# A change to a kernel

A Trainium2 kernel in raw Bass. Each change is traced through the code before it is run; then its result is given, and at the end why.

## The inputs

From the reference program:

~~~python
D_MODEL = 1024
BATCH = 1
SEQ = 256
DEPTH = 1
PLE_DIM = 256
MOBA_HEADS = 8
MOBA_HEAD_DIM = D_MODEL // 16
MOBA_WIDTH = MOBA_HEADS * MOBA_HEAD_DIM
MOBA_BLOCK = 256
MOBA_TOPK = 3
MOBA_Q_CHUNK = 64
RET_HEADS = 4
RET_HEAD_DIM = D_MODEL // 8
RET_WIDTH = RET_HEADS * RET_HEAD_DIM
RET_CHUNK = 256
MIX_WIDTH = MOBA_WIDTH + RET_WIDTH
IN_PROJ_WIDTH = 3 * MOBA_WIDTH + 4 * RET_WIDTH
SEQ_PAD_MULTIPLE = 256
D_FF = 2816
CONV_WIDTH = 3
RMS_EPS = 1e-6
GN_EPS = 1e-5
CHUNK = 64
EPS = 1e-6
ROPE_THETA = 10000.0
A_HEADS = 8
A_DK = 64
A_DV = 64
CONV_K = 4
B_HEADS = 8
B_KV_HEADS = 2
B_HD = 64
IDX_HEADS = 8
IDX_HD = 64
TOPK_MAX = 256
N_GROUPS = 4
EXPERTS_PER_GROUP = 4
N_EXPERTS = N_GROUPS * EXPERTS_PER_GROUP
TOPK_IN_GROUP = 2
D_EXPERT = 256
A_QK_W = A_HEADS * A_DK
A_V_W = A_HEADS * A_DV
B_Q_W = B_HEADS * B_HD
B_KV_W = B_KV_HEADS * B_HD
CONV_W = 2 * A_QK_W + A_V_W
D_IN = sum(n for _, n in IN_SPLITS)
_drawn_inputs = setup_inputs
def setup_inputs(seed=0):
    out = dict(first_inputs(seed))
    for name, value in second_inputs(seed + 1).items():
        if name != "x":
            out[name + "_2"] = value
    return out
def setup_inputs(seed=0):
    import zlib
    import numpy as np
    out = dict(_drawn_inputs(seed))
    spreads = {}
    factors = {'ret_norm': 3.156,
     'conv_b': 2.995,
     'ple_norm': 20.898,
     'b_gate_2': 8.0,
     'a_norm_g_2': 13.444,
     'b_router_group_2': 40.295,
     'b_router_expert_2': 20.314,
     'final_norm_g_2': 8.005,
     'norm2_g_2': 3.646}
    for name, (base, spread) in spreads.items():
        noise = np.random.default_rng([zlib.crc32(name.encode()), seed]).standard_normal(out[name].shape)
        drawn = base * np.exp(spread * noise) if base else spread * noise
        out[name] = jnp.asarray(drawn.astype(out[name].dtype))
    for name, factor in factors.items():
        out[name] = (out[name] * factor).astype(out[name].dtype)
    return out
~~~

## The kernel

This version passes the check below. Parts that the changes do not touch are left out, as marked.

~~~python
from contextlib import ExitStack
import numpy as np
import concourse.bass as bass
from concourse import mybir
from concourse.alu_op_type import AluOpType as ALU
F32 = mybir.dt.float32
F32R = mybir.dt.float32r
I32 = mybir.dt.int32
ACT = mybir.ActivationFunctionType
AX_X = mybir.AxisListType.X
P = 128
S = 256
NT = S // P
D = 1024
KD = D // P
HD = 64
HEADS = 8
# ... lines 18 to 20 left out
PLE_CHUNKS = 256 // P
CHUNK = 64
# ... lines 23 to 25 left out
RING = 6
# ... lines 27 to 40 left out
B_AZ = B_PLE_GATE + 2
B_IQ = B_AZ + 1
# ... lines 43 to 45 left out
B_GATES = B_AQ + 3
B_PROJ = B_GATES + 4
# ... lines 48 to 51 left out
N_HALVES = 2 * N_BLOCKS
# ... lines 53 to 78 left out
def weight_stream(a):
# ... lines 80 to 102 left out
    at = 0
# ... lines 104 to 127 left out
    for q, w in enumerate(qs):
        out[q // 2, :, (q % 2) * QUARTER:(q % 2 + 1) * QUARTER] = w
    small = np.concatenate([col["small"], col["i_w"]], axis=1)
    router = np.concatenate([a["w_router_group_2"][0], a["w_router_expert_2"][0]], axis=1)
# ... lines 132 to 138 stand in the diff
def delta_slots():
    first, second = [("decay", 0), ("begin", 0)], [("decay", 1), ("begin", 1)]
    first += [(stage, 0) for stage in STAGES]
    second += [(stage, 1) for stage in STAGES]
    for at, step in ((3, ("new", 0)), (5, ("old", 1)), (7, ("new", 1))):
        second.insert(at, step)
    return first + second + [("old", 2), ("new", 2), ("old", 3), ("new", 3)]
def delta_count(table, slots):
    short = sum(step in slots for step in (("old", 3), ("new", 3)))
    return sum(table[kind] for kind, _ in slots) - (short if table is DELTA_VECTOR else 0)
NORMED = (3,)
ROOT_ROWS = (0, 1, 4,)
ATTENTION = 1536 + 4096 + 2 * KD * S
TILE_NORMS = (3,)
# ... lines 153 to 159 stand in the diff
    at, out = 0, {}
    for name, n in sizes:
        out[name] = slice(at, at + n)
# ... lines 163 to 168 left out
CON, CON_N = columns(("ident", P), ("rotate", P), ("head_sum", P), ("tri", P), ("upper", P), ("tri_c", CHUNK),
                     ("upper_c", CHUNK), ("near_c", CHUNK), ("near_tc", CHUNK), ("far_c", CHUNK), ("ident_c", CHUNK), ("key_limit", P), ("chunk_ones", P), ("prior", N_EXPERTS), ("dist", S), ("decay", RET_HEADS * S))
CON_KEPT = CON["dist"].start
# ... lines 172 to 183 left out
def vector_columns(a):
# ... lines 185 to 187 left out
    for name, src in (("attn_norm", a["attn_norm"][0]), ("ffn_norm", a["ffn_norm"][0]), ("ple_norm", a["ple_norm"][0]),
                      ("norm1", a["norm1_g_2"][0]), ("norm2", a["norm2_g_2"][0]), ("ret_norm", a["ret_norm"][0]),
                      ("conv_b", a["conv_b"][0]), ("b_gate", a["b_gate_2"][0])):
# ... lines 191 to 196 left out
    half = HD // 2
# ... lines 198 to 200 left out
def shape_constants():
# ... lines 202 to 208 left out
    decay = np.where(lag[None] >= 0, np.exp(log_g[:, None, None] * np.maximum(lag, 0)[None]), 0.0) * P ** -0.5
# ... lines 210 to 233 left out
def program(nc, weights, smalls, x_in, p_in, vec_in, rows, con_in, slot_in, sel_in, pos_in, out):
    ctx = ExitStack()
    with ctx:
        made = {}
        def sem(name):
            if name not in made:
                made[name] = ctx.enter_context(nc.semaphore(name))
            return made[name]
# ... lines 242 to 246 left out
        h_at = nc.sbuf_base
        h_hi = sb("h_hi", KD * S, F32R)
# ... lines 249 to 254 stand in the diff
        sm_lo = sb("sm_lo", KD * 44, F32R)
        h_hi, h_lo, g_hi, g_lo = (x[:, :].rearrange("p (k s) -> p k s", s=S) for x in (h_hi, h_lo, g_hi, g_lo))
# ... lines 257 to 259 left out
        tok_at = nc.sbuf_base
# ... lines 261 to 264 left out
        con = sb("con", CON_KEPT)
        stat = sb("stat", 160)
        work_at = nc.sbuf_base
        work = sb("work", ARENA)
        def carve(at, *sizes):
            got = []
            for n in sizes:
                got.append(work[:, at:at + n])
                at += n
            assert at <= ARENA, at
            return got
        roots = stat[:, 64:96].rearrange("p (t n) -> p t n", t=NT)
        agg = stat[:, 112:128].rearrange("p (g s) -> p g s", s=2)
        bank = [ctx.enter_context(nc.psum_tensor(f"bank{i}", [P, 512], F32)) for i in range(8)]
# ... lines 279 to 288 left out
        dist, decay = con1[:, 0:S], con1[:, S:]
# ... lines 290 to 296 left out
        gain_squares = carve(1536, NT * D)[0].rearrange("p (t n) -> p t n", t=NT)
        cos, sin = carve(ARENA - 512, S, S)
        (angle, turns) = carve(ARENA - 1024, S, S)
        (aq, ak, av, az, gates) = carve(1536, 1024, 1024, 1024, 1024, 2 * KD * S)
        aq, ak, av, gates = (a.rearrange("p (f s) -> p f s", s=S) for a in (aq, ak, av, gates))
        az = az.rearrange("p (t n) -> p t n", t=NT)
        (bq, iq, bk, ik, bv, _, index, masks) = carve(
            ATTENTION, 1024, 1024, 512, S, S, 2048, NT * S, NT * S)
        (ik_bv,) = carve(ATTENTION + 2560, 512)
        bq, iq, bk, ik = (a.rearrange("p (f s) -> p f s", s=S) for a in (bq, iq, bk, ik))
        bv = bv.rearrange("p (t n) -> p t n", t=NT)
        index, masks = (a.rearrange("p (t n) -> p t n", t=NT) for a in (index, masks))
        silu_tanh = carve(ATTENTION + 6144, 1024)[0].rearrange("p (b n) -> p b n", b=2)
        squares = carve(ATTENTION + 3072, 2048)[0].rearrange("p (b n) -> p b n", b=4)
        roots_wide = carve(ATTENTION + 3072, 2048)[0].rearrange("p (t n) -> p t n", t=NT)
        def half_stream(t, g):
            got = {}
            for name, at, c in (("near", 0, CHUNK), ("near_t", 256, CHUNK), ("square", 512, CHUNK), ("pair", 768, P),
                                ("far", 1280, CHUNK), ("qk_t", 1536, CHUNK), ("m_both", 0, P), ("u", 0, CHUNK)):
                (x,) = carve(ATTENTION + 1792 * (2 * t + g) + at, 4 * c)
# ... lines 317 to 319 left out
        r_sb = [carve(at, 1024)[0].rearrange("p (h c) -> p h c", c=P) for at in (ATTENTION + 7168, 0)]
        k_dec = [carve(at, 512)[0].rearrange("p (h c) -> p h c", c=HD) for at in (ATTENTION + 8448, 1024)]
        (state,) = carve(ATTENTION + 8192, S)
        v_new, o_tmp = (carve(ATTENTION + 7168 + 512 * i, 512)[0].rearrange("p (g n) -> p g n", g=2) for i in range(2))
# ... lines 324 to 329 stand in the diff
        def rounded(name, of, at, cols):
            return nc.alloc_sbuf_tensor_at(name, [P, cols], F32R, offset=of + 4 * at)[:, :]
        slot_hi, slot_lo = (rounded(f"slot_{n}", work_at, i * TILES * D, TILES * D) for i, n in enumerate(("hi", "lo")))
# ... lines 333 to 337 left out
        spare = nc.alloc_sbuf_tensor_at("spare", [P, 4 * QUARTER], F32, offset=h_at)
# ... lines 339 to 342 left out
        def slot_raw(h):
            r = h % SLOT_RING
            if r < RING // 2:
                half = (N_HALVES + r) % (RING // 2)
# ... lines 347 to 367 left out
        (beta, beta_root, beta_half, decay_g, index_w, soft_a, soft_b) = (
            sb(n, NT * HEADS)[:, :].rearrange("p (t h) -> p t h", t=NT)
            for n in ("beta", "beta_root", "beta_half", "decay_g", "index_w", "soft_a", "soft_b"))
# ... lines 371 to 373 left out
        exp_g = sb("exp_g", NT * 24)[:, :].rearrange("p (t n) -> p t n", t=NT)
# ... lines 375 to 379 left out
        logits, keys, first, second, masked = (routes(64 * i, NT * n) for i, n in enumerate((20, 16, 16, 16, 16)))
        group_one, group_exp, second_exp = routes(320, 8), routes(328, 8), route[:, 336:338]
        group_max, group_sum, best_key, top, top2, w_first, w_second = (route[:, 340 + 2 * i:342 + 2 * i] for i in range(7))
# ... lines 383 to 390 stand in the diff
        block = ctx.enter_context(nc.Block())
        def ring(q):
            return slice(q % RING * QUARTER, (q % RING + 1) * QUARTER)
# ... lines 394 to 396 left out
        def _(sp):
            for t in range(NT):
                sp.dma_start(x3[:, t, :], x_in[t * P:(t + 1) * P, :]).then_inc(sem("x_loaded"), 16)
            def load_half(half, slot):
                src = weights[bass.ds(half, 1), :, :].rearrange("a p n -> (a p) n")
# ... lines 402 to 409 left out
            for half in range(N_HALVES - N_HALVES % 3, N_HALVES):
                sp.wait_ge(sem("lo_done"), 2 * half - 4)
                load_half(half, half % 3)
            for h in range(SLOT_HALVES):
# ... lines 414 to 434 left out
                src = weights[bass.ds(at, 1), :, :].rearrange("a p n -> (a p) n")
                sp.dma_start(slot_raw(h), src).then_inc(sem(f"slot_loaded{h % SLOT_RING}"), 16)
# ... lines 437 to 453 left out
        def _(act_e):
            for dst, src in ((ident, con_in[:, CON["ident"]]), (vec[:, :], vec_in)):
                act_e.dma_start(dst, src).then_inc(sem("first_constants"), 16)
            def load_constants():
                for dst, src in ((con[:, P:CON_KEPT], con_in[:, P:CON_KEPT]), (con1, con_in[:, CON_KEPT:]),
                                 (small_raw[:, :], smalls), (p_raw, p_in)):
                    act_e.dma_start(dst, src).then_inc(sem("constants_loaded"), 16)
# ... lines 461 to 542 left out
            def mix_hi(k, n, gain=None):
                act_e.wait_ge(sem("mix_turned"), n // 2 + 1)
                src = bank[4 + k // 2][:, (k % 2) * S:(k % 2 + 1) * S]
# ... lines 546 to 620 left out
            def gained_squares(c, t):
                act_e.wait_ge(sem("gained"), NT * c + t + 1)
                of = slice(c * 512, (c + 1) * 512)
                nc.scalar.activation(gain_squares[:, t, of], ple3[:, t, of], ACT.Square, scale=D ** -0.5,
                                     accum_out=tile_stat[:, t, 2 + c:3 + c]).then_inc(sem("tile_squares"), 1)
            def plain_squares(c, t):
                of = slice(c * 512, (c + 1) * 512)
# ... lines 628 to 676 left out
            def silu2(n, src):
                for i in range(2):
                    u = 28 + n
                    act_e.wait_ge(sem(f"pair_free{u % 2}"), 2 * (u // 2) + i + 1)
                    if n:
                        act_e.wait_ge(sem("silu_done"), 2 * (n - 1) + i + 1)
                    nc.scalar.activation(silu_tanh[:, i, :], src[:, 2 * i:2 * i + 2, :], ACT.Tanh, scale=0.5)\
                        .then_inc(sem("silu_tanh_ready"), 1)
            def index_relu(x):
                for odd in range(2):
                    act_e.wait_ge(sem("index_scores"), 2 * x + odd + 1)
                    nc.scalar.activation(bank[4 + odd][:, :], bank[4 + odd][:, :], ACT.Relu).then_inc(sem("index_relu"), 1)
# ... lines 689 to 701 left out
            def delta_stage(n, stage, t, g):
                d, first = delta[t][g], 4 + 2 * g
                def copy(dst, src):
                    nc.scalar.copy(dst, src).then_inc(sem(f"delta_scalar{g}"), 1)
                if DELTA_SCALAR[stage]:
                    act_e.wait_ge(sem(f"delta_ready{g}"), n + 1)
# ... lines 708 to 713 left out
                elif stage == "far":
                    copy(d["pair"], bank_part(first + 1, 0, P))
                elif stage == "solve":
                    own = slice(HD * g, HD * g + HD)
                    copy(w_t[t][own, :, :], bank_part(first, 0, P)[own, :, :])
            def delta_step(n, kind, t):
                if kind == "decay":
                    for g in range(2):
                        act_e.wait_ge(sem(f"delta_ready{g}"), n + 1)
                    for g in range(2):
# ... lines 724 to 734 stand in the diff
            def root():
                act_e.wait_ge(sem("square_sums"), 1)
                act_e.wait_ge(sem("constants_made"), 3)
                sums = bank[4][:, 0:32].rearrange("p (t n) -> p t n", t=NT)
                for i in range(2):
                    of = slice(8 * i, 8 * i + 8)
                    nc.scalar.activation(roots[:, :, of], sums[:, :, of], ACT.Sqrt, scale=(float(HD), 1.0)[i],
                                         bias=root_bias[:, i:i + 1]).then_inc(sem("rooted"), 1)
                act_e.wait_ge(sem("small_made"), 2)
                nc.scalar.activation(beta_root[:, :, :], beta[:, :, :], ACT.Sqrt).then_inc(sem("rooted"), 1)
            for q in range(4 * B_IQ, 4 * B_WOUT2):
                tick = q - 4 * B_IQ
                if tick == 2:
                    act_e.wait_ge(sem("constants_loaded"), 16 * N_CONSTANT_LOADS)
                    act_e.wait_ge(sem("small_made"), 1)
                    nc.scalar.activation(beta[:, :, :], small_tok[:, :, 0:8], ACT.Tanh, scale=0.5)
                    nc.scalar.activation(rate[:, :], row[:, ROW["a_log"]], ACT.Exp)
# ... lines 752 to 757 stand in the diff
                    store(B_KV, 26, (bk[:, :, :], ik_bv))
                if tick == 12:
                    store(B_BQ, 27, (bq[:, 0:2, :], bq[:, 2:4, :]))
# ... lines 761 to 771 stand in the diff
                for n in (2 * pairs - 2, 2 * pairs - 1):
                    if 0 <= n < HEADS:
                        p_turned_copy(HEADS + n)
                for n in (2 * pairs, 2 * pairs + 1):
                    if 0 <= n < HEADS:
                        exp(HEADS + n)
                delta_slot(2 * tick, delta_step)
                hi(q + LEAD)
                delta_slot(2 * tick + 1, delta_step)
                if tick in (12, 13, 14):
                    index_relu(tick - 12)
# ... lines 783 to 794 stand in the diff
                        mix_hi(k, 4 + k)
                if tick >= 28 and tick % 4 == 0 and tick < 44:
                    gate_tanh((tick - 28) // 4)
                if q >= 4 * (B_PROJ + 1) + 1:
                    merged_hi(q - 4 * (B_PROJ + 1) - 1)
# ... lines 800 to 820 left out
            nc.scalar.activation(group_exp, group_exp, ACT.Exp).then_inc(sem("choice_exp"), 1)
            act_e.wait_ge(sem("choice_in_ready"), 2)
            nc.scalar.activation(second_exp, second_exp, ACT.Exp).then_inc(sem("choice_exp"), 1)
# ... lines 824 to 874 left out
            for c in range(2):
                for t in range(NT):
                    act_e.wait_ge(sem("x_summed"), 8 + NT * c + t + 1)
                    of = slice(c * 512, (c + 1) * 512)
# ... lines 879 to 888 left out
        def _(pe):
            mm = nc.tensor.matmul
# ... lines 891 to 915 left out
            def feature_project(b, u, beside=lambda f: None, norm=None, middle=lambda f: None):
                await_pair(u)
                for f in range(4):
                    beside(f)
                    q = 4 * b + f
                    feature_quarter(q, q, pair(u)[f // 2][:, f % 2 * S:(f % 2 + 1) * S], norm=None if f else norm,
                                    middle=lambda: middle(f))
# ... lines 923 to 991 left out
            def scores(n, q3, k3, kf):
# ... lines 993 to 999 left out
            def turn_p(n):
                p = moba_p[:, n % 2 * 384:(n % 2 + 1) * 384]
                pe.wait_ge(sem("p_ready"), 2 * n + 2)
                if n >= 2:
                    pe.wait_ge(sem("head_stored"), 2 * (n - 1))
# ... lines 1005 to 1015 left out
            def ret_scores(h):
                if h == 0:
                    pe.wait_ge(sem("negated_ready"), 2 * HEADS)
# ... lines 1019 to 1022 left out
                mm(s[:, S:384], rk[:, h, P:S], rq[:, h, P:S], start=True, stop=True).then_inc(sem("ret_scores"), 1)
            def ret_out(h):
                s = ret_s[:, h % 2 * 384:(h % 2 + 1) * 384]
                o = bank[6 + h // 2][:, h % 2 * S:(h % 2 + 1) * S]
                if h == 0:
                    pe.wait_ge(sem("head_stored"), 2 * HEADS)
# ... lines 1029 to 1033 left out
                mm(o[:, P:S], s[:, S:384], rv[:, 1, e], start=False, stop=True).then_inc(sem("ret_out"), 1)
# ... lines 1035 to 1071 left out
            def mix_turn(k0):
                for k in range(k0, k0 + 4):
                    for t in range(NT):
                        ins = nc.tensor.transpose(bank[4 + k // 2][:, k % 2 * S + t * P:k % 2 * S + (t + 1) * P],
                                                  tok3[:, t, k * P:(k + 1) * P], ident)
                    if k % 2:
                        ins.then_inc(sem("mix_turned"), 1)
# ... lines 1079 to 1083 left out
            for n, (c, f) in enumerate(WOUT_ORDER):
# ... lines 1085 to 1089 left out
                pe.wait_ge(sem("mix_lo_done"), 2 * f + 2)
# ... lines 1091 to 1185 left out
            def rotate(r):
                src = (iq[:, 0:2, :], iq[:, 2:4, :], ik[:, 0:1, :], bk[:, :, :], bq[:, 0:2, :], bq[:, 2:4, :])[r]
# ... lines 1188 to 1195 left out
            def index_scores(x):
# ... lines 1197 to 1200 left out
                for odd in (0, 1):
                    if x:
                        pe.wait_ge(sem("index_added"), ((0, 0), (4, 8), (10, 12))[x][odd])
# ... lines 1204 to 1208 left out
            def kv_project(b, u):
# ... lines 1210 to 1214 left out
                second_beside(4 * (b - B_IQ) + 3)
# ... lines 1216 to 1219 left out
                        ins = three(pair(u)[1][:, S + t * P:S + (t + 1) * P], [x[:, k, :] for x in w],
                                    [x[:, k, t * P:(t + 1) * P] for x in (h_hi, h_lo)], k == 0, k == KD - 1, False)
                ins.then_inc(sem("quarter_done"), 1)
# ... lines 1223 to 1228 stand in the diff
                for n in (2 * pairs - 4, 2 * pairs - 3):
                    if 0 <= n < HEADS:
                        head_out(HEADS + n, bv, HD * (n // 4))
                if pairs == 0:
                    pe.wait_ge(sem("masks_ready"), NT)
                    pe.wait_ge(sem("rope_added"), 12)
                for n in (2 * pairs, 2 * pairs + 1):
                    if 0 <= n < HEADS:
                        scores(HEADS + n, bq, bk, lambda f: f // 2)
# ... lines 1238 to 1253 stand in the diff
                for t in range(NT):
                    for f in range(8):
                        at = f % 2 * S + t * P
                        ins = mm(bank[4][:, t * 16 + 2 * f:t * 16 + 2 * f + 2], squares[:, f // 2, at:at + P],
# ... lines 1258 to 1266 stand in the diff
                        ins = mm(bank[4 + i % 2][:, f * S + t * P:f * S + (t + 1) * P], of, ident, start=True, stop=True)
                ins.then_inc(sem("roots_spread"), 1)
            def delta_await(n, groups):
                for g in groups:
                    pe.wait_ge(sem(f"delta_scalar{g}"), delta_count(DELTA_SCALAR, DELTA_SLOTS[:n]))
                    pe.wait_ge(sem(f"delta_vector{g}"), delta_count(DELTA_VECTOR, DELTA_SLOTS[:n]))
            def delta_decay(n, t):
                if n:
                    delta_await(n, (0, 1))
                pe.wait_ge(sem("g_masked_ready"), 2 * (t + 1))
                for b, mask, x in ((6, "tri", g_upper[t]), (7, "upper", g_tri[t])):
                    for g in range(2):
                        ins = mm(bank[b][:, S * g:S * g + S], con[:, CON[mask]], x[:, g::2, :], start=True, stop=True)
                        if b == 7:
# ... lines 1281 to 1305 stand in the diff
                        for c in range(2):
                            rows = chunk_rows(c)
                            ins = mm(bank[b][rows, column + m * w:column + (m + 1) * w], lhs[rows, m, :], rhs[rows, m, :],
                                     start=True, stop=True)
                    return ins
                fourth_t, inverse_t = d["pair"][:, :, 0:CHUNK], d["pair"][:, :, CHUNK:P]
                if stage == "scores":
                    for column, other in ((0, ak), (S, aq)):
# ... lines 1314 to 1352 left out
                ins.then_inc(sem(f"delta_ready{g}"), 1)
            def old_state(n, c):
                t, rows = c // 2, chunk_rows(c)
                delta_await(n, (0, 1))
                for column, lhs, l0 in ((0, w_t[t], rows.start), (S, aq, t * P + rows.start)):
                    for m in range(4):
                        for g in range(2):
# ... lines 1360 to 1362 left out
                            if column and m == 3:
                                ins.then_inc(sem(f"delta_ready{g}"), 1)
            def new_values(n, c):
                t, rows = c // 2, chunk_rows(c)
                delta_await(n, (0, 1))
# ... lines 1368 to 1373 left out
                for g in range(2):
# ... lines 1375 to 1377 left out
                    ins.then_inc(sem(f"delta_ready{g}"), 1)
            def delta_step(n, kind, of):
                if kind == "decay":
                    delta_decay(n, of)
                elif kind == "begin":
                    delta_begin(n, of)
                elif kind == "old":
                    old_state(n, of)
                elif kind == "new":
                    new_values(n, of)
                else:
                    for g in range(2):
                        delta_stage(n, kind, of, g)
            def beside(block_):
                first = 4 * (block_ - B_IQ)
# ... lines 1393 to 1399 stand in the diff
            for i in range(3):
                feature_project(B_AQ + i, 28 + i, **with_middle(B_AQ + i))
            for i in range(4):
                feature_project(B_GATES + i, 31 + i, **with_middle(B_GATES + i))
            for i in range(2):
                for f in range(4):
                    q = 4 * (B_PROJ + i) + f
                    second_beside(q - 4 * B_IQ)
# ... lines 1408 to 1413 left out
                    if f == 0:
                        pe.wait_ge(sem("mix_lo_done"), 12 + 4 * i)
# ... lines 1416 to 1483 left out
            def gather_groups(ks):
                for k in ks:
                    if k >= 4:
                        pe.wait_ge(sem("slot_h_lo"), k // 2 * 2 - 2)
                    gather(bank[4 + k % 4][:, :], k, slice(0, GROUPS * P)).then_inc(sem("gathered"), 1)
# ... lines 1489 to 1601 left out
        def _(dve):
            V = nc.vector
            chain = [0]
            def link(ins):
                chain[0] += 1
                ins.then_inc(sem("vector_link"), 1)
                dve.wait_ge(sem("vector_link"), chain[0])
# ... lines 1609 to 1632 left out
            def widen_root():
                for t in range(NT):
                    V.tensor_copy(root_wide[:, t, :], stat[:, 4 + t:5 + t].broadcast_to([P, P])).then_inc(sem("root_widened"), 1)
# ... lines 1636 to 1656 left out
            def norm_lo_tile(n, gain, t, ks):
                of = slice(t * P, (t + 1) * P)
# ... lines 1659 to 1674 left out
            def store_head(n, at):
# ... lines 1676 to 1678 left out
                for t in range(NT):
                    V.tensor_scalar(tok3[:, t, at:at + HD], bank[6 + n % 2][:, 384 + HD * t:448 + HD * t],
                                    stat[:, 48 + i + t:49 + i + t], None, ALU.mult).then_inc(sem("head_stored"), 1)
# ... lines 1682 to 1704 left out
            for hi_, lo_, src in ((p_hi, p_lo, p_raw.rearrange("p (k s) -> p k s", s=S)),
                                  (sm_hi[:, :], sm_lo[:, :], small_raw[:, :])):
                link(V.tensor_copy(hi_, src))
                V.tensor_tensor(lo_, src, hi_.bitcast(F32), ALU.subtract).then_inc(sem("p_split"), 1)
# ... lines 1709 to 1724 left out
            dve.wait_ge(sem("bias_ready"), HEADS)
# ... lines 1726 to 1742 left out
            def mix_lo(k, n, gain=None):
                dve.wait_ge(sem("mix_hi_done"), n // 2 * 2 + 2)
                src, hi_ = bank[4 + k // 2][:, (k % 2) * S:(k % 2 + 1) * S], g_hi[:, k, :].bitcast(F32)
                if gain is None:
                    ins = V.tensor_tensor(g_lo[:, k, :], src, hi_, ALU.subtract)
                else:
                    ins = V.scalar_tensor_tensor(g_lo[:, k, :], src, gain, hi_, ALU.mult, ALU.subtract)
                ins.then_inc(sem("mix_lo_done"), 1)
# ... lines 1751 to 1849 left out
            def ple_add(c, t):
                of = slice(c * 512, (c + 1) * 512)
# ... lines 1852 to 1855 left out
                V.tensor_tensor(ple3[:, t, of], gate, norm_row[:, of], ALU.mult).then_inc(sem("gained"), 1)
# ... lines 1857 to 1884 left out
            def spread(column, n):
                return column.unsqueeze(2).broadcast_to([column.shape[0], column.shape[1], n])
            def each_of(a, n):
                return a.unsqueeze(1).broadcast_to([a.shape[0], n, a.shape[1]])
# ... lines 1889 to 1892 left out
            dve.wait_ge(sem("small_ready"), 1)
# ... lines 1894 to 1899 left out
            V.scalar_tensor_tensor(soft_b, soft_a, -1.0, soft_a, ALU.mult, ALU.min).then_inc(sem("small_made"), 1)
            dve.wait_ge(sem("soft_made"), 2)
            V.tensor_scalar(beta, beta, 0.5, 0.5, ALU.mult, ALU.add).then_inc(sem("small_made"), 1)
            link(V.scalar_tensor_tensor(decay_g, soft_a, 0.0, soft_b, ALU.max, ALU.add))
            link(V.tensor_scalar(decay_g, decay_g, -1.0, None, ALU.mult))
            V.tensor_tensor(decay_g, decay_g, each_of(rate[:, :], NT), ALU.mult).then_inc(sem("small_made"), 1)
            def rope(r):
# ... lines 1907 to 1912 left out
                V.tensor_tensor(turned, turned, each_of(sin, n), ALU.mult).then_inc(sem("rope_added"), 1)
                V.tensor_tensor(x, plain, each_of(cos, n), ALU.mult).then_inc(sem(f"pair_free{u % 2}"), 1)
# ... lines 1915 to 1917 left out
            def conv2(n, dst):
                u = 28 + n
                dve.wait_ge(sem("conv2_first"), 4 * n + 4)
                for back in (1, 2, 3):
                    for f in range(4):
                        if back > 1:
                            dve.wait_ge(sem("conv2_step"), 8 * n + 4 * (back - 2) + f + 1)
                        c = dst[:, f, back:S]
                        src = pair(u)[f // 2][:, f % 2 * S:(f % 2 + 1) * S - back]
                        ins = V.scalar_tensor_tensor(c, src, v("conv_w2", (4 * n + f) * 4 + 3 - back), c, ALU.mult, ALU.add)
                        if back < 3:
                            ins.then_inc(sem("conv2_step"), 1)
                        elif f % 2:
                            ins.then_inc(sem(f"pair_free{u % 2}"), 1)
            def silu2(n, dst):
                for i in range(2):
                    dve.wait_ge(sem("silu_tanh_ready"), 2 * n + i + 1)
                    x = dst[:, 2 * i:2 * i + 2, :]
                    V.scalar_tensor_tensor(x, silu_tanh[:, i, :].rearrange("p (f s) -> p f s", s=S), 1.0, x,
                                           ALU.add, ALU.mult).then_inc(sem("silu_done"), 1)
            added = [0]
            chosen = (bank[4][:, 0:P], bank[5][:, 0:S])
            def index_add(x):
# ... lines 1941 to 1943 left out
                for odd in range(2):
                    dve.wait_ge(sem("index_relu"), 2 * x + odd + 1)
                    for j, h in enumerate(heads[odd::2]):
                        src, w = bank[4 + odd][:, j * keys:(j + 1) * keys], index_w[:, t, h:h + 1]
# ... lines 1948 to 1956 left out
            def choose_keys():
# ... lines 1958 to 1966 left out
                def limit(t, acc, eight):
                    part = acc[:, t * P:(t + 1) * P]
                    return V.tensor_tensor(part, part if t else index[:, 0, 0:P], con[:, CON["key_limit"]], ALU.add)
# ... lines 1970 to 1972 left out
                    step(lambda t, acc, eight: V.match_replace(acc, eight, acc, -3e38))
                dve.wait_ge(sem("keys_chosen"), 2 * rounds[0])
# ... lines 1975 to 1980 stand in the diff
            index_add(0)
            rope(4)
            index_add(1)
            rope(5)
            index_add(2)
            choose_keys()
# ... lines 1987 to 1993 stand in the diff
                for n in (2 * pairs, 2 * pairs + 1):
                    if n < HEADS:
                        negate(HEADS + n, lambda t: masks[:, t, 0:(t + 1) * P])
                if pairs == 1:
# ... lines 1998 to 2026 stand in the diff
                    dve.wait_ge(sem(f"delta_scalar{g}"), delta_count(DELTA_SCALAR, DELTA_SLOTS[:n + 1]))
                    V.tensor_tensor(d["far"], d["near"], each_of(con[:, CON["far_c"]], 4), ALU.mult).then_inc(done, 1)
                    V.tensor_tensor(d["qk_t"], d["near_t"], each_of(con[:, CON["tri_c"]], 4), ALU.mult).then_inc(done, 1)
                    V.tensor_tensor(d["near"], d["near"], each_of(con[:, CON["near_c"]], 4), ALU.mult).then_inc(done, 1)
                    V.tensor_tensor(d["near_t"], d["near_t"], each_of(con[:, CON["near_tc"]], 4), ALU.mult)\
                        .then_inc(done, 1)
# ... lines 2033 to 2043 stand in the diff
                    V.tensor_tensor(k_dec[t][:, g::2, :], k[:, g::2, :], spread(exp_g[:, t, 8 + g:16:2], HD), ALU.mult)\
                        .then_inc(sem(f"delta_vector{g}"), 1)
            def delta_stage(n, stage, t, g):
                d, b = delta[t][g], 5 + 2 * g
                low, high, whole = bank_part(b, 0, CHUNK), bank_part(b, S, CHUNK), bank_part(b, 0, P)
                fourth_t, inverse_t = d["pair"][:, :, 0:CHUNK], d["pair"][:, :, CHUNK:P]
                dve.wait_ge(sem(f"delta_ready{g}"), n + 1)
                def made(ins):
                    ins.then_inc(sem(f"delta_vector{g}"), 1)
                if stage == "scores":
                    made(V.tensor_tensor(d["near"], low, d["near"], ALU.mult))
                    made(V.tensor_tensor(d["near_t"], low, d["near_t"], ALU.mult))
                    made(V.tensor_tensor(d["far"], low, d["far"], ALU.mult))
# ... lines 2057 to 2070 left out
                    made(V.tensor_tensor(d["square" if stage == "second" else "far"], each_of(con[:, CON["ident_c"]], 4), low,
                                         ALU.subtract))
# ... lines 2073 to 2076 left out
            def old_state(n, c):
                t, rows = c // 2, chunk_rows(c)
                for g in range(2):
                    own, done = slice(HD * g, HD * g + HD), sem(f"delta_vector{g}")
                    dve.wait_ge(sem(f"delta_ready{g}"), n + 1)
# ... lines 2082 to 2090 left out
            def new_state(n, c):
                t, rows = c // 2, chunk_rows(c)
                for g in range(2):
                    own = slice(HD * g, HD * g + HD)
                    dve.wait_ge(sem(f"delta_ready{g}"), n + 1)
# ... lines 2096 to 2098 left out
                    elif c < 3:
                        V.tensor_tensor(x, x, fresh, ALU.add).then_inc(sem(f"delta_vector{g}"), 1)
                for g in range(2):
                    o = tok3[rows, t, 0:512].rearrange("p (m two c) -> p m two c", two=2, c=HD)[:, :, g, :]
                    inside = four(bank[5 + 2 * g][rows, 0:S])
                    if c == 0:
                        ins = V.tensor_copy(o, inside)
# ... lines 2106 to 2114 stand in the diff
                    delta_begin(n, of)
                elif kind == "old":
                    old_state(n, of)
                elif kind == "new":
                    new_state(n, of)
                else:
                    for g in range(2):
                        delta_stage(n, kind, of, g)
            def project(i, f):
                u = 35 + 2 * i + f // 2
                dve.wait_ge(sem("quarter_done"), 4 * (B_PROJ + i) + f + 1)
# ... lines 2126 to 2132 left out
            for g in range(2):
                dve.wait_ge(sem(f"delta_vector{g}"), delta_count(DELTA_VECTOR, DELTA_SLOTS))
# ... lines 2135 to 2187 left out
            V.tensor_tensor(group_exp, glog, spread(group_max, 4), ALU.subtract).then_inc(sem("choice_in_ready"), 1)
# ... lines 2189 to 2260 left out
            for i in range(DENSE):
                dve.wait_ge(sem(f"pair_free{1 - i}"), 42 + 2 * i)
                x = e_act[:, i, :].rearrange("p (f s) -> p f s", s=S)
                V.tensor_tensor(x, x, each_of(bank[2][:, i * S:(i + 1) * S], 2), ALU.mult).then_inc(sem("expert_act_ready"), 1)
# ... lines 2265 to 2330 left out
            def final_gain(t, c):
                dve.wait_ge(sem("x_summed"), 8 + NT * c + t + 1)
                of = slice(c * 512, (c + 1) * 512)
# ... lines 2334 to 2381 left out
~~~

## The check

Each version is built for the chip and then run in the instruction-level simulator with its race detector on. The run must end, and the outputs must be finite and agree with the reference within bounds. A version can fail by a data race, a semaphore race, a deadlock, NaN or inf, wrong values, a read of memory that it has not written, or a refusal by the build. The simulator fills memory that was never written with NaN and refuses most reads of bytes that still belong to an earlier tile.

## Change 1, to the kernel above

~~~diff
--- before.py
+++ after.py
@@ -132,7 +132,7 @@
     smalls = [w.reshape(KD, P, -1).transpose(1, 0, 2).reshape(P, -1) for w in (small, router)]
     return out, np.ascontiguousarray(np.concatenate(smalls, axis=1))
 STAGES = ("scores", "square", "fourth", "eighth", "inverse", "far", "second", "third", "solve")
-DELTA_SCALAR = {"decay": 2, "begin": 1, "scores": 0, "square": 1, "fourth": 1, "eighth": 1, "inverse": 0, "far": 1,
+DELTA_SCALAR = {"decay": 2, "begin": 0, "scores": 0, "square": 1, "fourth": 1, "eighth": 1, "inverse": 0, "far": 1,
                 "second": 0, "third": 0, "solve": 1, "old": 0, "new": 0}
 DELTA_VECTOR = {"decay": 4, "begin": 2, "scores": 4, "square": 2, "fourth": 2, "eighth": 1, "inverse": 1, "far": 2,
                 "second": 1, "third": 1, "solve": 1, "old": 3, "new": 2}
@@ -153,7 +153,7 @@
 HEAD_TICK = 19
 DELTA_SLOTS = delta_slots()
 HEAD_PAIRS = HEADS // 2
-DELTA_START = 2 * (HEAD_TICK + HEAD_PAIRS + 3)
+DELTA_START = 2 * (HEAD_TICK + HEAD_PAIRS + 3) - 1
 def turned_bank(n, k):
     return (4, 6, 5, 7)[k // 2] if n == 2 and n not in NORMED else 4 + k // 2
 def columns(*sizes):
@@ -249,6 +249,7 @@
         h_lo = sb("h_lo", KD * S, F32R)
         g_hi = sb("g_hi", KD * S, F32R)
         g_lo = sb("g_lo", KD * S, F32R)
+        p_at = nc.sbuf_base
         p_hi = sb("p_hi", PLE_CHUNKS * S, F32R)
         p_lo = sb("p_lo", PLE_CHUNKS * S, F32R)
         sm_hi = sb("sm_hi", KD * 44, F32R)
@@ -324,6 +325,9 @@
         w_t = [carve(ATTENTION + 3584 * t + 256, 512)[0].rearrange("p (m c) -> p m c", c=P) for t in range(NT)]
         g_upper, g_tri = ([carve(ATTENTION + 3584 * t + 1792 * i + 768, 512)[0].rearrange("p (h c) -> p h c", c=CHUNK)
                            for t in range(NT)] for i in range(2))
+        for of, at, name in ((g_upper, 0, "g_upper_first"), (g_tri, 4 * PLE_CHUNKS * S, "g_tri_first")):
+            of[0] = nc.alloc_sbuf_tensor_at(name, [P, PLE_CHUNKS * S], F32, offset=p_at + at)[:, :].rearrange(
+                "p (h c) -> p h c", c=CHUNK)
         (o_squares,) = carve(ATTENTION, 1024)
         (_, _, _, _, e_act, selectors, comb, comb_t, route, slot_con, slot_route, logit_rows) = carve(0, TILES * D, TILES * D, NT * SLOTS, TILES * S, 1024, DENSE * P, NT * N_EXPERTS, S, 354, SLOT_CON_N,
                           200, S)
@@ -383,8 +387,8 @@
         def bank_part(i, at, c):
             return bank[i][:, at:at + 4 * c].rearrange("p (m c) -> p m c", c=c)
         def delta_slot(half, run):
-            n = half - DELTA_START
-            if 0 <= n < len(DELTA_SLOTS):
+            n = 0 if half == DELTA_START - 1 else half - DELTA_START
+            if half != DELTA_START and 0 <= n < len(DELTA_SLOTS):
                 run(n, *DELTA_SLOTS[n])
         def chunk_rows(c):
             return slice(CHUNK * (c % 2), CHUNK * (c % 2 + 1))
@@ -724,11 +728,6 @@
                         for b, name in ((6, "near"), (7, "near_t")):
                             nc.scalar.activation(delta[t][g][name], bank_part(b, S * g, CHUNK), ACT.Exp)\
                                 .then_inc(sem(f"delta_scalar{g}"), 1)
-                elif kind == "begin":
-                    act_e.wait_ge(sem("delta_ready1"), n + 1)
-                    for g in range(2):
-                        of = (slice(0, 16), slice(16, 24))[g]
-                        nc.scalar.activation(exp_g[:, t, of], bank[6][:, of], ACT.Exp).then_inc(sem(f"delta_scalar{g}"), 1)
                 elif kind in STAGES:
                     for g in range(2):
                         delta_stage(n, kind, t, g)
@@ -752,6 +751,10 @@
                     nc.scalar.activation(soft_b[:, :, :], soft_b[:, :, :], ACT.Exp).then_inc(sem("soft_made"), 1)
                     act_e.wait_ge(sem("soft_made"), 1)
                     nc.scalar.activation(soft_b[:, :, :], soft_b[:, :, :], ACT.Ln, bias=1.0).then_inc(sem("soft_made"), 1)
+                if tick == 5:
+                    act_e.wait_ge(sem("small_ready"), 2)
+                    nc.scalar.activation(exp_g[:, :, :], bank[5][:, 0:NT * 24].rearrange("p (t n) -> p t n", t=NT), ACT.Exp)\
+                        .then_inc(sem("soft_made"), 1)
                 if tick == 4:
                     store(B_IQ, 25, (iq[:, 0:2, :], iq[:, 2:4, :]))
                 if tick == 8:
@@ -761,11 +764,12 @@
                 if tick in (16, 20, 24):
                     n = (tick - 16) // 4
                     conv2_first(n, (aq, ak, av)[n])
-                if tick == 4 * (B_PROJ + 1 - B_IQ):
+                if tick == 4 * (B_PROJ - B_IQ) + 2:
                     prepare_root()
                     act_e.wait_ge(sem("other_sums"), 2)
                     nc.scalar.activation(stat[:, 96:112], stat[:, 64:80], ACT.Sqrt, scale=1.0 / HD, bias=eps[:, 0:1])\
                         .then_inc(sem("other_roots"), 1)
+                if tick == 4 * (B_PROJ + 1 - B_IQ):
                     for k in range(4):
                         mix_hi(k, 12 + k, v("a_norm"))
                 pairs = tick - HEAD_TICK
@@ -783,12 +787,12 @@
                 if tick in (18, 22, 25):
                     n = (18, 22, 25).index(tick)
                     silu2(n, (aq, ak, av)[n])
-                if tick == 23:
+                if tick == 22:
                     for i in range(4):
                         act_e.wait_ge(sem("silu_done"), 4)
                         nc.scalar.square(squares[:, i, :], (aq, ak)[i // 2][:, 2 * (i % 2):2 * (i % 2) + 2, :])\
                             .then_inc(sem("squared"), 1)
-                if tick == HEAD_TICK + HEAD_PAIRS + 1:
+                if tick == HEAD_TICK + HEAD_PAIRS:
                     root()
                 if tick == HEAD_TICK + HEAD_PAIRS + 2:
                     for k in range(4, 8):
@@ -1223,6 +1227,10 @@
             def second_beside(tick):
                 if tick in (6, 7, 10, 11, 13, 14):
                     rotate((6, 7, 10, 11, 13, 14).index(tick))
+                if tick == 4:
+                    decay_sums()
+                if tick == 12:
+                    pe.wait_ge(sem("soft_made"), 3)
                 if tick in (12, 13, 14):
                     index_scores(tick - 12)
                 pairs = tick - HEAD_TICK
@@ -1238,16 +1246,35 @@
                 for n in (2 * pairs - 2, 2 * pairs - 1):
                     if 0 <= n < HEADS:
                         turn_p(HEADS + n)
-                if pairs == HEAD_PAIRS + 1:
-                    square_sums()
+                if pairs == HEAD_PAIRS + 2:
+                    pe.wait_ge(sem("head_stored"), 4 * HEADS)
+                delta_slot(2 * tick, delta_step)
                 if pairs == HEAD_PAIRS + 2:
                     spread_roots(0)
                     spread_roots(1)
-                    pe.wait_ge(sem("head_stored"), 4 * HEADS)
-                    mix_turn(4)
+            def second_middle(tick):
+                if tick == HEAD_TICK + HEAD_PAIRS:
+                    square_sums()
+                if tick == HEAD_TICK + HEAD_PAIRS + 1:
                     spread_roots(2)
                     spread_roots(3)
-                delta_slot(2 * tick, delta_step)
+                if tick == HEAD_TICK + HEAD_PAIRS + 2:
+                    for g in range(2):
+                        pe.wait_ge(sem(f"delta_scalar{g}"), delta_count(DELTA_SCALAR, DELTA_SLOTS[:1]))
+                    mix_turn(4)
+                delta_slot(2 * tick + 1, delta_step)
+            def decay_sums():
+                pe.wait_ge(sem("small_made"), 3)
+                for t in range(NT):
+                    g, at = decay_g[:, t, :], 24 * t
+                    mm(bank[5][:, at:at + 8], con[:, CON["tri"]], g, start=True, stop=True)
+                    mm(bank[5][:, at + 8:at + 16], con[:, CON["upper"]], g, start=True, stop=True)
+                    for c in range(2):
+                        for odd in range(2):
+                            ins = mm(bank[5][HD * odd:HD * (odd + 1), at + 16 + 4 * c:at + 20 + 4 * c],
+                                     con[:, CON["chunk_ones"]][:, c * CHUNK:(c + 1) * CHUNK], g[:, odd::2],
+                                     start=True, stop=True)
+                ins.then_inc(sem("small_ready"), 1)
             def square_sums():
                 pe.wait_ge(sem("negated_ready"), 4 * HEADS)
                 pe.wait_ge(sem("squared"), 4)
@@ -1258,9 +1285,9 @@
                                  con[:, CON["head_sum"]][:, 0:P:HD], start=True, stop=True)
                 ins.then_inc(sem("square_sums"), 1)
             def spread_roots(i):
-                pe.wait_ge(sem("roots_widened"), i // 2 + 1)
-                if i >= 2:
-                    pe.wait_ge(sem("qk_normed"), i - 1)
+                pe.wait_ge(sem("roots_widened"), 2 - i // 2)
+                if i < 2:
+                    pe.wait_ge(sem("qk_normed"), i + 1)
                 for f in range(2):
                     for t in range(NT):
                         of = roots_wide[:, t, (4 * i + 2 * f) * HD:(4 * i + 2 * f + 2) * HD]
@@ -1281,25 +1308,17 @@
                             ins.then_inc(sem(f"delta_ready{g}"), 1)
             def delta_begin(n, t):
                 pe.wait_ge(sem("qk_normed"), 4)
-                pe.wait_ge(sem("mix_lo_done"), 12)
-                delta_await(n, (0, 1))
-                for dst, src in ((bank[4], ak), (bank[5], av)):
+                pe.wait_ge(sem("silu_done"), 6)
+                for g, (dst, src) in enumerate(((bank[5], av), (bank[4], ak))):
                     for f in range(4):
                         ins = nc.tensor.transpose(dst[:, f * P:(f + 1) * P], src[:, f, t * P:(t + 1) * P], ident)
-                ins.then_inc(sem("delta_ready0"), 1)
-                g = decay_g[:, t, :]
-                mm(bank[6][:, 0:8], con[:, CON["tri"]], g, start=True, stop=True)
-                mm(bank[6][:, 8:16], con[:, CON["upper"]], g, start=True, stop=True)
-                for c in range(2):
-                    for odd in range(2):
-                        ins = mm(bank[6][HD * odd:HD * (odd + 1), 16 + 4 * c:20 + 4 * c],
-                                 con[:, CON["chunk_ones"]][:, c * CHUNK:(c + 1) * CHUNK], g[:, odd::2],
-                                 start=True, stop=True)
-                ins.then_inc(sem("delta_ready1"), 1)
+                    ins.then_inc(sem(f"delta_ready{g}"), 1)
             def delta_stage(n, stage, t, g):
                 d, first, second = delta[t][g], 4 + 2 * g, 5 + 2 * g
                 at = HD * g
                 delta_await(n, (0, 1) if stage == "scores" else (g,))
+                if stage == "scores":
+                    pe.wait_ge(sem("mix_lo_done"), 12)
                 def each(b, column, lhs, rhs):
                     w = rhs.shape[2]
                     for m in range(4):
@@ -1393,7 +1412,7 @@
                 return {"beside": lambda f: second_beside(first + f)}
             def with_middle(block_):
                 first = 4 * (block_ - B_IQ)
-                return beside(block_) | {"middle": lambda f: delta_slot(2 * (first + f) + 1, delta_step)}
+                return beside(block_) | {"middle": lambda f: second_middle(first + f)}
             feature_project(B_IQ, 25)
             kv_project(B_KV, 26)
             feature_project(B_BQ, 27, **with_middle(B_BQ))
@@ -1975,6 +1994,12 @@
                 for t, (acc, _) in enumerate(tiles):
                     V.tensor_scalar(masks[:, t, 0:(t + 1) * P], acc, -2e38, -1e31, ALU.is_gt, ALU.mult)\
                         .then_inc(sem("masks_ready"), 1)
+            def delta_masks(t):
+                dve.wait_ge(sem("small_made"), 3)
+                for dst, mask in ((g_upper[t], "upper_c"), (g_tri[t], "tri_c")):
+                    V.tensor_tensor(dst, each_of(con[:, CON[mask]], HEADS), spread(decay_g[:, t, :], CHUNK), ALU.mult)\
+                        .then_inc(sem("g_masked_ready"), 1)
+            delta_masks(0)
             dve.wait_ge(sem("rope_tables"), 1)
             for r in range(4):
                 rope(r)
@@ -1987,7 +2012,23 @@
             conv2(0, aq)
             silu2(0, aq)
             dve.wait_ge(sem("masks_ready"), NT)
+            def widen_roots():
+                dve.wait_ge(sem("rooted"), 3)
+                V.tensor_scalar(beta_half, beta_root, 0.5, None, ALU.mult).then_inc(sem("beta_half_ready"), 1)
+                link(V.reciprocal(roots, roots))
+                link(V.tensor_tensor(roots[:, :, 8:16], roots[:, :, 8:16], beta_root, ALU.mult))
+                for i in (1, 0):
+                    V.tensor_copy(roots_wide[:, :, 512 * i:512 * (i + 1)].rearrange("p t (h c) -> p t h c", c=HD),
+                                  roots[:, :, 8 * i:8 * i + 8].unsqueeze(3).broadcast_to([P, NT, 8, HD]))\
+                        .then_inc(sem("roots_widened"), 1)
+            def norm_qk(i, n):
+                dve.wait_ge(sem("roots_spread"), n)
+                x = (aq, ak)[i // 2][:, 2 * (i % 2):2 * (i % 2) + 2, :]
+                V.tensor_tensor(x, x, bank[4 + i % 2][:, :].rearrange("p (f s) -> p f s", s=S), ALU.mult)\
+                    .then_inc(sem("qk_normed"), 1)
             for pairs in range(HEAD_PAIRS + 2):
+                if pairs == HEAD_PAIRS + 1:
+                    widen_roots()
                 for n in (2 * pairs - 4, 2 * pairs - 3):
                     if n >= 0:
                         store_head(HEADS + n, 512 + HD * n)
@@ -1998,29 +2039,6 @@
                     conv2(1, ak)
                 if pairs == 3:
                     silu2(1, ak)
-            conv2(2, av)
-            dve.wait_ge(sem("rooted"), 3)
-            V.tensor_scalar(beta_half, beta_root, 0.5, None, ALU.mult).then_inc(sem("beta_half_ready"), 1)
-            link(V.reciprocal(roots, roots))
-            link(V.tensor_tensor(roots[:, :, 8:16], roots[:, :, 8:16], beta_root, ALU.mult))
-            for i in range(2):
-                V.tensor_copy(roots_wide[:, :, 512 * i:512 * (i + 1)].rearrange("p t (h c) -> p t h c", c=HD),
-                              roots[:, :, 8 * i:8 * i + 8].unsqueeze(3).broadcast_to([P, NT, 8, HD]))\
-                    .then_inc(sem("roots_widened"), 1)
-            for i in range(4):
-                dve.wait_ge(sem("roots_spread"), i + 1)
-                x = (aq, ak)[i // 2][:, 2 * (i % 2):2 * (i % 2) + 2, :]
-                V.tensor_tensor(x, x, bank[4 + i % 2][:, :].rearrange("p (f s) -> p f s", s=S), ALU.mult)\
-                    .then_inc(sem("qk_normed"), 1)
-            for k in range(4, 8):
-                mix_lo(k, 4 + k)
-            silu2(2, av)
-            dve.wait_ge(sem("silu_done"), 6)
-            def delta_masks(t):
-                dve.wait_ge(sem("small_made"), 3)
-                for dst, mask in ((g_upper[t], "upper_c"), (g_tri[t], "tri_c")):
-                    V.tensor_tensor(dst, each_of(con[:, CON[mask]], HEADS), spread(decay_g[:, t, :], CHUNK), ALU.mult)\
-                        .then_inc(sem("g_masked_ready"), 1)
             def delta_decay(n, t):
                 for g in range(2):
                     d, done = delta[t][g], sem(f"delta_vector{g}")
@@ -2033,11 +2051,11 @@
             def delta_begin(n, t):
                 k, val = (b[:, :].rearrange("p (h c) -> p h c", c=HD) for b in (bank[4], bank[5]))
                 dve.wait_ge(sem("beta_half_ready"), 1)
+                dve.wait_ge(sem("soft_made"), 3)
                 dve.wait_ge(sem("delta_ready0"), n + 1)
                 V.tensor_tensor(r_sb[t][:, :, 0:HD], val, spread(beta_half[:, t, :], HD), ALU.mult)\
                     .then_inc(sem("delta_vector0"), 1)
-                for g in range(2):
-                    dve.wait_ge(sem(f"delta_scalar{g}"), delta_count(DELTA_SCALAR, DELTA_SLOTS[:n + 1]))
+                dve.wait_ge(sem("delta_ready1"), n + 1)
                 V.tensor_tensor(r_sb[t][:, :, HD:P], k, spread(exp_g[:, t, 0:8], HD), ALU.mult)\
                     .then_inc(sem("delta_vector1"), 1)
                 for g in range(2):
@@ -2106,9 +2124,20 @@
                     else:
                         ins = V.tensor_tensor(o, inside, four(o_tmp[rows, g, :]), ALU.add)
                     ins.then_inc(sem(f"delta_vector{g}"), 1)
-            for t in range(NT):
-                delta_masks(t)
+            norm_qk(2, 1)
+            norm_qk(3, 2)
+            conv2(2, av)
+            delta_decay(0, 0)
+            norm_qk(0, 3)
+            norm_qk(1, 4)
+            silu2(2, av)
+            for k in range(4, 8):
+                mix_lo(k, 4 + k)
+            delta_begin(1, 0)
+            delta_masks(1)
             for n, (kind, of) in enumerate(DELTA_SLOTS):
+                if n < 2:
+                    continue
                 if kind == "decay":
                     delta_decay(n, of)
                 elif kind == "begin":
~~~

### Trace

1. Hunks in order.
- `DELTA_SCALAR["begin"]` goes 1 to 0. `DELTA_START` becomes 2*(19+4+3)-1 = 51.
- `p_at` is recorded. `g_upper[0]` and `g_tri[0]` move from the arena onto `p_hi` and `p_lo`.
- `delta_slot` maps half 50 to n=0, skips half 51, and half 52 gives n=1.
- ACT: the "begin" exp is removed. One exp of bank 5 into `exp_g` runs at tick 5 (`soft_made` 3). `prepare_root` and other_roots, the squares, and `root` run earlier.
- PE: `decay_sums` at tick 4 (bank 5, `small_ready`), a `soft_made` wait at tick 12, and new `second_middle`. The spread order becomes 2, 3, 0, 1. `delta_begin` loses its sums and its mix wait; "scores" gains the mix wait.
- DVE: `delta_masks(0)` moves early. `widen_roots` goes inside the pairs loop. The tail is reordered, with `delta_decay(0, 0)` before `norm_qk(0, 3)`.

2. Slot numbering. Tick 25 (pairs 6): `delta_slot(50)` runs n=0 ("decay", 0), and half 51 does nothing. Tick 26: half 52 runs n=1 ("begin", 0). PE and ACT share this helper. DVE issues `delta_decay(0, 0)` and `delta_begin(1, 0)` by hand and skips n < 2 in the loop, so the numbering agrees.

3. Is `g_upper[0]` large enough and written first? 8 heads x 64 = 512 columns = `PLE_CHUNKS * S`, and `4 * PLE_CHUNKS * S` = 2048 bytes is the size of `p_hi`. `delta_masks(0)` gives `g_masked_ready` 2 and `delta_masks(1)` gives 4, matching `2 * (t + 1)`. The printed names p_hi/p_lo belong to the earlier PLE work. `small_made` 3 follows the `small_ready` wait, which belongs to a later projection. PE's readers of `p_hi` are in left-out lines; no fault is visible.

4. `decay_sums`: can its inputs be unready? PE waits `small_made` 3, whose last increment is on the write of `decay_g`. That write follows `soft_made` 2, which ACT reaches after its `constants_loaded` wait, so `con` is loaded too. Bank 5 columns run 0 to 47. ACT waits `small_ready` 2 before the exp, and the next printed user of bank 5, `index_scores(0)` at tick 12, is preceded by `pe.wait_ge(sem("soft_made"), 3)`. DVE's `delta_begin` waits `soft_made` 3 before reading `exp_g`. The replacement of the old "begin" exp is covered.

5. Could the early root chain deadlock? At tick 22 ACT runs `silu2(1)`, then waits `silu_done` 4, supplied by DVE at pairs 3 after `negate` of heads 14 and 15. PE's `square_sums` runs in `second_middle(23)` after `negated_ready` 32 and `squared` 4. ACT's `root` at tick 23 waits `square_sums`. DVE's `widen_roots` comes at pairs 5, after storing heads 12 and 13, which PE needs (`head_stored` 28) to turn head 15. Tick 24: `spread_roots(2)` waits `roots_widened` 1, given by i=1 first in `for i in (1, 0)`. No cycle shows.

6. PSUM at tick 25. `delta_decay` writes banks 6 and 7 after `head_stored` 32. `mix_turn(4)` overwrites banks 6 and 7 only after the `delta_scalar` counts of slot 0, so the ACT exps have finished reading. Spreads 0 and 1 reuse banks 4 and 5 behind `qk_normed` 1 and 2. `delta_begin` waits `qk_normed` 4, and "scores" takes over the `mix_lo_done` 12 wait. These close.

7. Arena overlap, since decay now precedes the q normalization. Which bytes does `delta_decay(0, 0)` write? `half_stream` carves at `ATTENTION + 1792 * (2 * t + g) + at`. For t=0, g=1 the base is 1792, so near is 1792 to 2048, near_t 2048 to 2304, far (at 1280) 3072 to 3328, and qk_t (at 1536) 3328 to 3584.
`roots_wide` is `carve(ATTENTION + 3072, 2048)` viewed as "p (t n)", so t=0 lies at 3072 to 4096. Its columns 0 to 511, the q half, lie at 3072 to 3584. That is exactly far and qk_t of group 1.

8. Are the q roots still needed then? `spread_roots(i)` reads `roots_wide[:, t, (4 * i + 2 * f) * HD:...]`. For t=0, i=0 reads columns 0 to 255 (3072 to 3327) and i=1 reads 256 to 511 (3328 to 3583). The new order leaves i=0 and i=1 until tick 25, after `delta_slot(50)`. The k roots, spread at tick 24, are not the ones in collision.

9. Does any wait order these PE reads before the DVE writes? DVE's sequence is `norm_qk(2, 1)`, `norm_qk(3, 2)`, `conv2(2, av)`, `delta_decay(0, 0)`, `norm_qk(0, 3)`. Before the decay it has waited for `roots_spread` 2 only. Inside the decay the wait is `delta_scalar{g}` for `DELTA_SLOTS[:1]`, raised by ACT exps that wait `delta_ready{g}` 1. PE raises `delta_ready` on the bank 7 decay matmuls, issued before `spread_roots(0)`. So that chain orders the write only after matmuls that precede the spread. `conv2(2)` waits `conv2_first` 12 and its own steps, which also say nothing of spreads 0 and 1. The waits that do, `roots_spread` 3 and 4, stand after the decay.

10. Does the other direction order them? `spread_roots(0)` waits `roots_widened` 2 and `qk_normed` 1; `spread_roots(1)` waits `qk_normed` 2. DVE gives all of these before `delta_decay`. Nothing orders the write of `d["far"]` or `d["qk_t"]` against the read. The removed arrangement had all four `roots_spread` waits ahead of every delta slot on DVE. The Trainium skill's overview page states that engines run in parallel and synchronize only through semaphores, so program position on PE gives DVE nothing.

11. Remaining places. `delta_masks(1)` writes 4352 to 4864 and 6144 to 6656, over roots and tanh scratch, but only after `norm_qk(1, 4)` and `silu2(2, av)`. ACT's early near writes fall at 0 to 512 and 1792 to 2304, over bq, iq and bk; PE waits `head_stored` 32 before the decay that releases them.

12. Weighing. Semaphore counts and banks hold. The one fault is the group 1 far and qk_t write over the q half of `roots_wide`, unordered with PE's spread reads in every schedule. PE may well read first in time because DVE has `conv2(2)` to do, so the values may be right, but the race detector should report a data race in SBUF.

Verdict before the run: it fails with a data race (chance of passing: 6 in 100).

### Result

The version failed with a data race.

~~~text
RaceCondition: Single-core race (core 0)
WRITE(work) without proper synchronization with prior op READ(work) which is PE instruction #3057, but this WRITE is only synchronized with PE instructions through #3056.
Prior Instruction I-4668 :  PE Matmult wait:S[qk_normed]>=1 out=[dt.float32@bank4_set:[[512, 128], [1, 128]]] in=[dt.float32@con_set:[[1296, 128], [1, 128]], dt.float32@work_set+12800:[[18688, 128], [1, 128]]] start_tensor_calc=True stop_tensor_calc=True tile_size=(128, 128) tile_position=(0, 0) 
Current Instruction I-8492 : DVE TensorTensor wait:S[delta_scalar1]>=2 out=[dt.float32@work_set+12800:[[18688, 128], [1, 256]]] in=[dt.float32@work_set+11520:[[18688, 128], [1, 256]], dt.float32@con_set+896:[[1296, 128], [0, 4], [1, 64]]] op=AluOpType.mult  update:S[delta_vector1]++1
~~~

## Trying a fix

Steps 7 to 9 found it. `ATTENTION` is 9728, so +12800 is 9728 + 3072: the current line's output, `d["far"]`, and the prior line's second input, `roots_wide` in `spread_roots(0)`. The current line's +11520 input is `d["near"]`. The decay must follow `roots_spread` 4, already awaited by `norm_qk(1, 4)`.

~~~diff
--- before.py
+++ after.py
@@ -2128,7 +2128,7 @@
             norm_qk(3, 2)
             conv2(2, av)
-            delta_decay(0, 0)
             norm_qk(0, 3)
             norm_qk(1, 4)
+            delta_decay(0, 0)
             silu2(2, av)
             for k in range(4, 8):
~~~

`norm_qk(1, 4)` waits for the last spread before `d["far"]` and `d["qk_t"]` are written. PE's decay matmuls and spreads 0 and 1 need nothing from DVE's decay, so no cycle arises. `delta_vector` totals stay the same, and the first reader of them is "scores". The remaining risk is a later fault that this race hid, such as the new waits of `delta_begin` or the earlier `prepare_root`. Chance of passing: 84 in 100.

The patched version passed the check.

The pass confirms the cause: with `norm_qk(1, 4)` ahead of the decay, the reported race is gone and none was hidden behind it. The patched version was not run on a chip. The patch cures the fault. It gives up the change's order of decay before the q normalization. By the printed code, a wait for `roots_spread` 4 just ahead of group 1's `far` write would also order the `far` and `qk_t` writes after the spread reads. It would keep the decay ahead of the q normalization. That variant was not run.

## Why change 1 failed

The rule is in the Trainium skill's architecture page: engines run in parallel and synchronize only through semaphores, and unsynchronized access to the same memory is a real hazard. Before the change, all four `roots_spread` waits preceded every delta slot on DVE, and that protected the shared arena bytes. A chip could therefore spoil the q roots if DVE came first; `conv2(2, av)` may hide this.

The trace in hindsight. Steps 7 to 9 decided it, and they hold. The message names only the overlap of `far`; that of `qk_t`, at 3328 to 3584 from `ATTENTION`, stands in the code, and the patched order covers it too. Step 3 rested on left-out readers of `p_hi`, and step 4 spoke only of the next printed user of bank 5. The pass of the patched version, which keeps both moves, settles those doubts for the checker.

To carry over. When a stage is moved ahead of another on one engine and scratch is carved from one arena, compute the byte ranges the stage reads and writes. Then check that waits order every conflicting access by another engine before or after the stage, whichever the values need.
